# A change to a kernel

A Trainium2 kernel in raw Bass. Each change is traced through the code before it is run; then its result is given, and at the end why.

## The inputs

From the reference program:

~~~python
D_MODEL = 1024
BATCH = 1
SEQ = 256
DEPTH = 1
CHUNK = 64
EPS = 1e-6
GLA_HEADS = 4
GLA_DK = 64
GLA_DV = 128
GLA_GATE_RANK = 16
GLA_GATE_TAU = 16.0
GLA_GATE_BIAS_INIT = 2.0
ATT_HEADS = 8
ATT_DH = 64
N_BACK_CHUNKS = 8
BAND_CHUNKS = N_BACK_CHUNKS + 1
REL_CLIP = 256
MASK_VALUE = -1e30
N_EXPERTS = 32
TOP_K = 4
D_FF = D_MODEL
SWIGLU_ALPHA = 1.702
SWIGLU_LIMIT = 7.0
MOE_BLOCK = 256
GLA_QK_W = GLA_HEADS * GLA_DK
GLA_V_W = GLA_HEADS * GLA_DV
ATT_W = ATT_HEADS * ATT_DH
MIX_W = GLA_V_W + ATT_W
IN_SIZES = (GLA_QK_W, GLA_QK_W, GLA_V_W, GLA_GATE_RANK, GLA_V_W, ATT_W, ATT_W, ATT_W)
IN_W = sum(IN_SIZES)
IN_SPLITS = [int(s) for s in np.cumsum(IN_SIZES)[:-1]]
kernel_name = "hybrid_gla_bandattn_moe_block"
_drawn_inputs = setup_inputs
def setup_inputs(seed: int = 0) -> dict:
    key = jax.random.key(seed)
    ks = jax.random.split(key, 17)
    f32 = jnp.float32
    L, D = DEPTH, D_MODEL
    nrm = lambda k, shape, s: jax.random.normal(k, shape, f32) * s
    return {
        "x": nrm(ks[0], (BATCH, SEQ, D), 1.0),
        "norm1_g": 1.0 + nrm(ks[1], (L, D), 0.02),
        "w_in": nrm(ks[2], (L, D, IN_W), D ** -0.5),
        "gla_gate_up": nrm(ks[3], (L, GLA_GATE_RANK, GLA_QK_W), GLA_GATE_RANK ** -0.5),
        "gla_gate_bias": GLA_GATE_BIAS_INIT + nrm(ks[4], (L, GLA_QK_W), 0.1),
        "gla_norm_g": 1.0 + nrm(ks[5], (L, GLA_DV), 0.02),
        "q_norm_g": 1.0 + nrm(ks[6], (L, ATT_DH), 0.02),
        "k_norm_g": 1.0 + nrm(ks[7], (L, ATT_DH), 0.02),
        "rel_bias": nrm(ks[8], (L, ATT_HEADS, 2 * REL_CLIP + 1), 0.3),
        "w_out": nrm(ks[9], (L, MIX_W, D), MIX_W ** -0.5),
        "norm2_g": 1.0 + nrm(ks[10], (L, D), 0.02),
        "router_w": nrm(ks[11], (L, D, N_EXPERTS), D ** -0.5),
        "router_b": nrm(ks[12], (L, N_EXPERTS), 0.01),
        "moe_w_in": nrm(ks[13], (L, N_EXPERTS, D, 2 * D_FF), D ** -0.5),
        "moe_b_in": nrm(ks[14], (L, N_EXPERTS, 2 * D_FF), 0.01),
        "moe_w_out": nrm(ks[15], (L, N_EXPERTS, D_FF, D), D_FF ** -0.5),
        "moe_b_out": nrm(ks[16], (L, N_EXPERTS, D), 0.01),
    }
def setup_inputs(seed=0):
    import zlib
    import numpy as np
    out = dict(_drawn_inputs(seed))
    spreads = {}
    factors = {'q_norm_g': 3.012,
     'k_norm_g': 8.0,
     'moe_b_in': 8.0,
     'moe_b_out': 8.0,
     'gla_norm_g': 2.912,
     'router_b': 2.815}
    for name, (base, spread) in spreads.items():
        noise = np.random.default_rng([zlib.crc32(name.encode()), seed]).standard_normal(out[name].shape)
        drawn = base * np.exp(spread * noise) if base else spread * noise
        out[name] = __import__('jax').numpy.asarray(drawn.astype(out[name].dtype))
    for name, factor in factors.items():
        out[name] = (out[name] * factor).astype(out[name].dtype)
    return out
~~~

## The kernel

This version passes the check below. Parts that the changes do not touch are left out, as marked.

~~~python
import math
from contextlib import ExitStack
import concourse.bass as bass
from concourse import mybir
P = 128
D = 1024
S = 256
T = S // P
CHUNK = 64
NCH = S // CHUNK
KD = D // P
EPS = 1e-6
GH, GDK, GDV, GRANK, GTAU = 4, 64, 128, 16, 16.0
AH, ADH = 8, 64
REL_CLIP = 256
MASK_VALUE = -1e30
NE, TOPK, F = 32, 4, 1024
ALPHA, LIMIT = 1.702, 7.0
SIG_LIMIT = 1.0 / (1.0 + math.exp(-ALPHA * LIMIT))
GROUP = 512
UNITS = 4
SPLITS = 3
# ... lines 23 to 27 left out
PAIRS = 2
EPI = 2 * PAIRS
ITERS = NE // EPI
SPARE_F = 2048
ROWS_IN, ROWS_OUT = 2, 4
CHUNK_F = ROWS_IN * 2 * F
RING = 8
# ... lines 35 to 48 left out
AX = mybir.AxisListType.X
def build(nc, x, norm1_g, w_in, gla_gate_up, gla_gate_bias, gla_norm_g, q_norm_g, k_norm_g,
          rel_bias, w_out, norm2_g, router_w, router_b, moe_w_in, moe_b_in, moe_w_out,
          moe_b_out, out):
    with ExitStack() as ctx:
        def sb(name, shape, dt=F32):
# ... lines 55 to 60 stand in the diff
        acc = sb("acc", [P, T, D])
        area = sb("area", [P, 15104])
# ... lines 63 to 69 stand in the diff
        slot_iota = sb("slot_iota", [P, SLOTS])
        expert_iota = sb("expert_iota", [P, NE])
        expert_diff = sb("expert_diff", [P, P])
        pair_first = sb("pair_first", [P, NE // 2])
        gains = sb("gains", [P, 19 + KD])
        w_router = sb("w_router", [P, KD, NE])
# ... lines 76 to 82 stand in the diff
        top_idx_f = sb("top_idx_f", [P, T, 8])
        top_exp = sb("top_exp", [P, T, TOPK])
        counts = sb("counts", [1, 64])
        flags = sb("flags", [1, 32], I32)
        def part(base, off, *dims):
            n = 1
            for d in dims:
                n *= d
            v = base[:, off:off + n]
            if len(dims) == 1:
                return v
            names = "abc"[:len(dims)]
            return v.rearrange("p (%s) -> p %s" % (" ".join(names), " ".join(names)),
                               **{c: d for c, d in zip(names, dims)})
# ... lines 97 to 99 left out
        w_high = [split_part(2 * KD * S + i * 2 * GROUP, 2, GROUP) for i in range(SPLITS)]
        w_low = [split_part(2 * KD * S + (SPLITS + i) * 2 * GROUP, 2, GROUP) for i in range(SPLITS)]
# ... lines 102 to 107 stand in the diff
        decay_tok = part(area, o + 1024, T, S)
        k_dec = part(area, o + 1536, T, S)
# ... lines 110 to 112 left out
        out_gate = part(area, o + 5120, T, GROUP)
# ... lines 114 to 119 left out
        spare = ring[:, :, :].rearrange("p s f -> p (s f)")
# ... lines 121 to 126 left out
        square = part(spare, A0 + 11264, 2 * GROUP)
        b_in_raw = part(spare, 5 * SPARE_F, 2 * D)
# ... lines 129 to 151 stand in the diff
        route_tmp = part(area, 15040, T, NE)
        bank = [ctx.enter_context(nc.psum_tensor(f"bank{i}", [P, 512], F32)) for i in range(8)]
        g1_in, g1_turned, g1_ready = map(sem, ("g1_in", "g1_turned", "g1_ready"))
        x_in0, params_in, small_in, rel_in, bias_in = map(sem, ("x_in0", "params_in", "small_in", "rel_in", "bias_in"))
# ... lines 156 to 159 left out
        w_out_full = [sem(f"w_out_full{b}") for b in range(2)]
        extra_full = [sem(f"extra_full{i}") for i in range(EXTRA)]
        ring_full = [sem(f"ring_full{s}") for s in range(RING)]
        piece_full = {c: [sem(f"piece_full{c}_{i}") for i in range(PIECES[c] - 1)] for c in PIECES}
        result_ready = sem("result_ready")
        pool_step, ident_ready, consts_ready, bias_split = map(sem, ("pool_step", "ident_ready", "consts_ready", "bias_split"))
        vec_step, act_step = sem("vec_step"), sem("act_step")
        sq1, root1, rstd1 = map(sem, ("sq1", "root1", "rstd1"))
        router_scaled, low_rank_ready = map(sem, ("router_scaled", "low_rank_ready"))
# ... lines 169 to 173 left out
        lr_psum, lrT_psum, lr_ready, z_psum, abs_z, log_ready = map(sem, ("lr_psum", "lrT_psum", "lr_ready", "z_psum", "abs_z", "log_ready"))
        qk_squared, qk_summed, qk_root, qk_normed = map(sem, ("qk_squared", "qk_summed", "qk_root", "qk_normed"))
        qkT_psum, qkT_ready = map(sem, ("qkT_psum", "qkT_ready"))
        score_psum, score_ready, max_ready, exp_ready, prob_ready = map(
            sem, ("score_psum", "score_ready", "max_ready", "exp_ready", "prob_ready"))
        glaq_psum, glaq_ready = map(sem, ("glaq_psum", "glaq_ready"))
        rev_psum, rev_exp, kdec_ready = map(sem, ("rev_psum", "rev_exp", "kdec_ready"))
        probT_psum, probT_ready = map(sem, ("probT_psum", "probT_ready"))
        u_psum, state_ready = map(sem, ("u_psum", "state_ready"))
        att_psum, att_ready = map(sem, ("att_psum", "att_ready"))
        gate_sig, gla_psum, gla_squared, gla_summed, gla_root, gla_normed = map(
            sem, ("gate_sig", "gla_psum", "gla_squared", "gla_summed", "gla_root", "gla_normed"))
# ... lines 186 to 197 stand in the diff
        lin_clipped, sig_ready, gate_ready, hidden_ready = map(
            sem, ("lin_clipped", "sig_ready", "gate_ready", "hidden_ready"))
        hiddenT_psum, hiddenT_ready, gatherT_psum, gatherT_ready = map(
            sem, ("hiddenT_psum", "hiddenT_ready", "gatherT_psum", "gatherT_ready"))
# ... lines 202 to 207 stand in the diff
            return (rnd - 1) * ITERS + quad
        def all_rounds(eng, run, last=None, more=None):
# ... lines 210 to 213 left out
            eng.wait_ge(flags_ready, 1)
# ... lines 215 to 239 left out
        def _(sp):
# ... lines 241 to 263 left out
            def fill_ring(slot, quad, c):
                fill(ring[:, slot, :], ring_full[slot], quad, c)
            def fill_piece(slot, quad, c, i):
                fill(ring[:, slot, :], ring_full[slot] if i == PIECES[c] - 1 else piece_full[c][i], quad, c, i)
            def fill_extra(i):
                fill(extra[i], extra_full[i], 0, FIRST_EXTRA + i)
# ... lines 270 to 284 left out
            sp.dma_start(area[GRANK:GRANK + 1, o + 6528:o + 6784], gla_gate_bias).then_inc(small_in, 16)
            sp.dma_start(w_router[:, :, :], router_w[0].rearrange("(k p) n -> p k n", p=P)).then_inc(small_in, 16)
# ... lines 287 to 293 left out
            for i in range(3):
                rows = slice(32 * i, 32 * i + 32)
# ... lines 296 to 302 stand in the diff
                sp.wait_ge(w_low_ready, UNITS * (g - 1))
# ... lines 304 to 310 stand in the diff
                fill_ring(slot, 0, slot)
            sp.wait_ge(gla_summed, 2)
# ... lines 313 to 326 stand in the diff
                    if first and FIRST_EXTRA + RING <= c < 2 * RING:
                        continue
                    if static(it, ITERS - 1) and c in PIECES:
                        if c % 2 == 0:
                            sp.wait_ge(chunks_used, it * ITER_CHUNKS + c - RING + 2)
# ... lines 332 to 335 left out
                    sp.wait_ge(chunks_used, it * ITER_CHUNKS + c - RING + 1)
                    fill_ring(c % RING, quad, c)
            def store(n):
                dh, t = divmod(n, 2)
                cols = slice(dh * GROUP, (dh + 1) * GROUP)
# ... lines 341 to 352 left out
        def _(pool):
            steps = [0]
            def step(ins):
                steps[0] += 1
                ins.then_inc(pool_step, 1)
                pool.wait_ge(pool_step, steps[0])
# ... lines 359 to 366 left out
            step(pool.memset(state[:, :, :, :], 0.0))
            step(pool.memset(chunk_of[0:64, 0:1], 1.0))
# ... lines 369 to 376 stand in the diff
            step(pool.iota(expert_iota[:, :], [[1, NE]], base=0, channel_multiplier=0,
                           allow_small_or_imprecise_dtypes=True))
# ... lines 379 to 384 left out
            pool.memset(bias_parts[96:128, :], 0.0).then_inc(consts_ready, 1)
# ... lines 386 to 399 left out
        def _(act):
# ... lines 401 to 476 left out
            def exps(t):
                act.wait_ge(max_ready, t + 1)
                for h in range(AH):
                    ins = act.activation(scores[t][:, h, :], scores[t][:, h, :], ACT.Exp,
                                         bias=stat[:, 8 + 8 * t + h:9 + 8 * t + h],
                                         accum_out=stat[:, 96 + 8 * t + h:97 + 8 * t + h])
# ... lines 483 to 487 left out
            act.activation(k_dec, decay_tok, ACT.Exp, scale=-1.0).then_inc(abs_z, 1)
            act.wait_ge(abs_z, 2)
            act.wait_ge(consts_ready, 1)
            act.activation(decay_tok, k_dec, ACT.Ln, bias=ones[:, 0:1]).then_inc(abs_z, 1)
# ... lines 492 to 496 left out
            act.activation(decay_tok, bank[4][:, :].rearrange("p (t n) -> p t n", t=T), ACT.Exp,
                           scale=1.0 / GTAU).then_inc(rev_exp, 1)
# ... lines 499 to 504 stand in the diff
                act.activation(probT[0][:, 4 * n:4 * n + 4, 0:P],
                               bank[n][:, :].rearrange("p (a b) -> p a b", a=4), ACT.Copy).then_inc(probT_ready, 1)
            act.wait_ge(proj_ready, 12)
            act.wait_ge(bias_split, 1)
            act.activation(out_gate, proj[:, :, 5 * GROUP:6 * GROUP], ACT.Sigmoid).then_inc(gate_sig, 1)
            for n in range(4):
                act.wait_ge(probT_psum, n + 3)
                dst = probT[0][:, 4 * n:4 * n + 4, P:S] if n < 2 else probT[1][:, 4 * (n - 2):4 * (n - 2) + 4, :]
                act.activation(dst, bank[(0, 1, 6, 7)[n]][:, :].rearrange("p (a b) -> p a b", a=4), ACT.Copy)\
# ... lines 514 to 548 stand in the diff
                for a in range(PAIRS):
                    j = it * PAIRS + a
# ... lines 551 to 567 left out
        def _(dve):
            steps = [0]
            def step(ins):
                steps[0] += 1
                ins.then_inc(vec_step, 1)
                dve.wait_ge(vec_step, steps[0])
# ... lines 574 to 669 left out
            dve.scalar_tensor_tensor(log_a, bank[2][:, :].rearrange("p (t n) -> p t n", t=T), 0.0, decay_tok,
                                     ALU.min, ALU.subtract).then_inc(log_ready, 1)
# ... lines 672 to 675 left out
            low_parts(1)
            dve.wait_ge(rev_exp, 1)
# ... lines 678 to 683 stand in the diff
                t, c = divmod(n, 2)
                ub = bank[2 + 2 * c + t]
                for pr in range(2):
                    for b in range(2):
                        rows, cols = slice(64 * b, 64 * b + 64), slice(P * b, P * b + P)
# ... lines 689 to 691 left out
                        else:
                            ins = dve.scalar_tensor_tensor(state[rows, n, pr, cols], state[rows, n - 1, pr, cols],
                                                           stat[rows, 24 + 4 * pr + n:25 + 4 * pr + n], u,
                                                           ALU.mult, ALU.add)
# ... lines 696 to 702 stand in the diff
                                  square[:, t * GROUP:(t + 1) * GROUP].rearrange("p (h d) -> p h d", h=GH),
# ... lines 704 to 709 stand in the diff
                    ins = dve.scalar_tensor_tensor(gla_o[:, t, cols], bank[2 + t][:, cols],
# ... lines 711 to 768 stand in the diff
                                          mask[:, :, :], ALU.add, ALU.mult))
            for r in range(ROUNDS):
                ins = dve.tensor_scalar(slot_of[:, :, r, :], rank, -1.0 - SLOTS * r, None, ALU.add)
# ... lines 772 to 777 stand in the diff
                    dve.tensor_scalar(flags[0:1, flag_column(0, r):flag_column(0, r) + ITERS], counts[0:1, 32:40],
                                      float(SLOTS * r), None, ALU.is_gt)
                step(dve.tensor_reduce(counts[0:1, 40:41], counts[0:1, 32:40], AX, ALU.max))
                dve.tensor_scalar(flags[0:1, 24:25], counts[0:1, 40:41], float(SLOTS), None, ALU.is_gt)\
                    .then_inc(flags_ready, 1)
# ... lines 783 to 796 left out
            def route(j, a, quad, rnd, gated):
                for e in range(2):
                    for t in range(T):
                        n = quad * EPI + 2 * a + e
                        at = slot_of[:, t, rnd, bass.ds(n, 1)]
                        if gated:
                            ins = dve.tensor_scalar(pick_gated[a][:, t, e * SLOTS:(e + 1) * SLOTS], slot_iota[:, :],
# ... lines 804 to 810 stand in the diff
                    dve.wait_ge(pack_psum, 2 * j + n + 1)
                    g = gains[:, G2ROW + 4 * n:G2ROW + 4 * n + 4].unsqueeze(2)
                    dve.tensor_tensor(xeT[a][:, 4 * n:4 * n + 4, :], bank[6 + n][:, :].rearrange("p (c s) -> p c s", c=4),
                                      g.to_broadcast([P, 4, P]), ALU.mult).then_inc(pack_ready, 1)
            def hidden(j):
                for hf in range(2):
# ... lines 817 to 824 left out
                    dve.scalar_tensor_tensor(act_t[:, hf, :], bank[hf][:, :], LIMIT, sig[:, hf, :], ALU.min, ALU.mult)\
                        .then_inc(hidden_ready, 1)
            def combine(j):
                for n in range(4):
                    dh, t = divmod(n, 2)
                    if n:
                        dve.wait_ge(comb_psum, 3 * j + n)
# ... lines 832 to 838 stand in the diff
                if not first:
# ... lines 840 to 863 left out
        def _(pe):
# ... lines 865 to 1002 left out
            for n in range(NCH):
                t, c = divmod(n, 2)
                pe.wait_ge(state_ready, 4 if n == 0 else n + 1)
                for pr in range(2):
                    ins = pe.matmul(bank[2 + t][64 * c:64 * c + 64, pr * S:(pr + 1) * S],
# ... lines 1008 to 1041 stand in the diff
                    ins = pe.transpose(bank[4 + h // 2][:, (h % 2) * S + t * P:(h % 2) * S + (t + 1) * P],
# ... lines 1043 to 1082 stand in the diff
                return extra[c - FIRST_EXTRA] if first and FIRST_EXTRA <= c < RING else ring[:, c % RING, :]
            def row_arrived(it, c, b, count):
# ... lines 1085 to 1092 left out
            def arrived(it, c, first):
                if first and FIRST_EXTRA <= c < RING:
                    pe.wait_ge(extra_full[c - FIRST_EXTRA], 16)
# ... lines 1096 to 1118 stand in the diff
                    if k % (KD // 2) == 0:
                        pe.wait_ge(pack_ready, 2 * j + 1 + 2 * k // KD)
                    rows, b = divmod(k, ROWS_IN)
# ... lines 1122 to 1226 left out
~~~

## The check

Each version is built for the chip and then run in the instruction-level simulator with its race detector on. The run must end, and the outputs must be finite and agree with the reference within bounds. A version can fail by a data race, a semaphore race, a deadlock, NaN or inf, wrong values, a read of memory that it has not written, or a refusal by the build. The simulator fills memory that was never written with NaN and refuses most reads of bytes that still belong to an earlier tile.

## Change 1, to the kernel above

~~~diff
--- before.py
+++ after.py
@@ -55,6 +55,9 @@
             return ctx.enter_context(nc.sbuf_tensor(name, shape, dt))
         def sem(name):
             return ctx.enter_context(nc.semaphore(name))
+        with nc.sbuf_tensor("below_area", [P, RING * CHUNK_F + T * D], F32):
+            with nc.sbuf_tensor("mix_parts", [P, 8192 + KD * S], F32R) as mix_parts:
+                mixes = mix_parts[:, :]
         with nc.sbuf_tensor("split_parts", [P, 5 * SPARE_F], F32R) as split_parts:
             parts = split_parts[:, :]
         ring = sb("ring", [P, RING, CHUNK_F])
@@ -63,7 +66,9 @@
         bias_parts = sb("bias_parts", [P, 3 * D], BF16)
         ident = sb("ident", [P, P])
         later = sb("later", [P, P])
-        before = sb("before", [P, P])
+        earlier = sb("earlier", [P, P], BF16)
+        ones16 = sb("ones16", [P, P], BF16)
+        four_idents = sb("four_idents", [P, NE])
         ones = sb("ones", [P, P])
         chunk_of = sb("chunk_of", [P, 2])
         eps = sb("eps", [P, 1])
@@ -76,7 +81,7 @@
         b_router = sb("b_router", [P, NE])
         stat = sb("stat", [P, 128])
         gates = sb("gates", [P, T, NE])
-        mask = sb("mask", [P, T, NE])
+        mask = sb("mask", [P, T, NE], BF16)
         slot_of = sb("slot_of", [P, T, ROUNDS, NE])
         top_val = sb("top_val", [P, T, 8])
         top_idx = sb("top_idx", [P, T, 8], U32)
@@ -102,6 +107,7 @@
         hT = part(area, 0, KD, S)
         mixT = hT
         proj = part(area, 2048, T, 6 * GROUP)
+        proj_parts = mixes[:, 2048:2048 + T * 6 * GROUP]
         o = 8192
         gla_qT = part(area, o, 2, S)
         log_a = part(area, o + 512, T, S)
@@ -129,23 +135,26 @@
         b_out_raw = part(area, o + 4096, D)
         bias_rest = part(area, o + 5120, D)
         w_buf = [part(spare, (12 + 2 * (g % 2)) * SPARE_F, KD, GROUP) for g in range(6)]
-        w_out_sb = part(spare, 12 * SPARE_F, KD, D)
+        w_out_half = [part(spare, (14 - 2 * i) * SPARE_F, KD // 2, D) for i in range(2)]
+        proj_cols = [(t * 6 + 2 * i) * GROUP for t in range(T) for i in range(3)]
+        mix_high = [part(proj_parts, proj_cols[i], 2, GROUP) for i in range(3)]
+        mix_low = [part(proj_parts, proj_cols[3 + i], 2, GROUP) for i in range(3)]
+        mixT_high = part(mixes, 0, KD, S)
+        mixT_low = part(mixes, o, KD, S)
         extra = [part(area, at, CHUNK_F) for at in (0, 9216)]
         sig = part(area, 1024, 2, GROUP)
         lin_c = part(area, 2048, 2, GROUP)
         act_t = part(area, 3072, 2, GROUP)
-        h2_parts = [part(area, 4096 + 1024 * i, 1024).bitcast(BF16).rearrange("p (t d) -> p t d", t=T)
-                    for i in range(3)]
+        x1 = part(area, 4096, 2, T, GROUP)
         x1T = part(area, 7168, KD, S)
+        logits_T = part(area, 12288, S)
         xeT = [part(area, 7168 + 1024 * i, KD, P) for i in range(PAIRS)]
-        h2_rest = part(area, 9216, D)
-        squares2 = part(area, 10240, 512).bitcast(BF16)
+        squares2 = [part(area, 13376 + i * GROUP // 2, GROUP // 2).bitcast(BF16) for i in range(4)]
         actT = part(area, 9216, KD, P)
         y_sb = part(area, 10240, 2, GROUP)
         gatherT = part(area, 13376, S)
-        pick = [part(area, 13632 + 128 * i, 128).bitcast(BF16).rearrange("p (t s) -> p t s", t=T)
-                for i in range(PAIRS)]
-        pick_gated = [part(area, 13888 + 256 * i, T, P) for i in range(PAIRS)]
+        pick = [part(area, 13632 + 256 * i, T, P) for i in range(PAIRS)]
+        pick_gated = [part(area, 6144 + 256 * i, T, P) for i in range(PAIRS)]
         bias_pick = [part(area, 14400 + 64 * i, 64).bitcast(BF16) for i in range(PAIRS)]
         onehot = part(area, 14528, T * TOPK, NE)
         gated_hot = part(area, 14784, T * TOPK, NE)
@@ -186,12 +195,13 @@
         glaT_psum, glaT_ready = map(sem, ("glaT_psum", "glaT_ready"))
         att_mixed, mix_psum, x1_ready = map(sem, ("att_mixed", "mix_psum", "x1_ready"))
         sq2, root2, rstd2 = map(sem, ("sq2", "root2", "rstd2"))
-        part0_ready, rest_ready, part1_ready, h2_ready = map(
-            sem, ("part0_ready", "rest_ready", "part1_ready", "h2_ready"))
+        mix_high_ready, mix_low_ready, mix_units_used = map(sem, ("mix_high_ready", "mix_low_ready", "mix_units_used"))
+        att_low_ready, gla_low_ready, gate_applied = map(sem, ("att_low_ready", "gla_low_ready", "gate_applied"))
+        sq2_bias, logitT_psum, logitT_ready = map(sem, ("sq2_bias", "logitT_psum", "logitT_ready"))
         x1T_psum, x1T_act, x1T_dve, logit_psum, top_ready, top_expd = map(
             sem, ("x1T_psum", "x1T_act", "x1T_dve", "logit_psum", "top_ready", "top_expd"))
-        mask_ready, rank_psum, slots_ready, flags_ready = map(
-            sem, ("mask_ready", "rank_psum", "slots_ready", "flags_ready"))
+        mask_ready, rank_psum, count_psum, slots_ready, flags_ready = map(
+            sem, ("mask_ready", "rank_psum", "count_psum", "slots_ready", "flags_ready"))
         gated_ready, bias_pick_ready = map(sem, ("gated_ready", "bias_pick_ready"))
         chunks_used, route_ready, pack_psum, pack_ready, hidden_psum = map(
             sem, ("chunks_used", "route_ready", "pack_psum", "pack_ready", "hidden_psum"))
@@ -202,6 +212,10 @@
         y_psum, y_ready, comb_psum, comb_added = map(sem, ("y_psum", "y_ready", "comb_psum", "comb_added"))
         G1, G2, GN, GQ, GK, G2ROW = 0, KD, 2 * KD, 2 * KD + 1, 2 * KD + 2, 2 * KD + 3
         block = ctx.enter_context(nc.Block())
+        MIX_UNITS = ((2, 0), (2, 1), (3, 0), (3, 1), (0, 0), (1, 0), (0, 1), (1, 1))
+        def mix_weights(u):
+            pair, dh = MIX_UNITS[u]
+            return w_out_half[pair // 2][:, 2 * (pair % 2):2 * (pair % 2) + 2, dh * GROUP:(dh + 1) * GROUP]
         def static(it, n):
             return isinstance(it, int) and it == n
         def flag_column(quad, rnd):
@@ -296,7 +310,7 @@
                 sp.dma_start(b_in_raw[rows, :], moe_b_in[0]).then_inc(bias_in, 16)
                 sp.dma_start(b_out_raw[rows, :], moe_b_out[0]).then_inc(bias_in, 16)
             def load_w_out(b):
-                sp.dma_start(w_out_sb[:, 4 * b:4 * b + 4, :],
+                sp.dma_start(w_out_half[b],
                              w_out[0, b * 512:(b + 1) * 512, :].rearrange("(k p) n -> p k n", p=P))\
                     .then_inc(w_out_full[b], 16)
             for g in (AV, GQK, GV, OG):
@@ -304,7 +318,7 @@
                 load_group(g)
             for b in range(2):
                 sp.wait_ge(w_low_ready, UNITS * (GV + b + 1))
-                load_w_out(b)
+                load_w_out(1 - b)
             sp.wait_ge(units_used, UNITS * 6)
             sp.wait_ge(bias_split, 1)
             for slot in range(3):
@@ -313,14 +327,15 @@
             sp.wait_ge(att_psum, 2)
             for slot in range(3, 6):
                 fill_ring(slot, 0, slot)
-            sp.wait_ge(att_mixed, 1)
+            sp.wait_ge(mix_low_ready, 4)
+            fill_ring(6, 0, 6 + RING)
+            sp.wait_ge(mix_units_used, 4)
+            sp.wait_ge(gla_low_ready, 2)
+            fill_extra(1)
+            sp.wait_ge(mix_low_ready, 8)
             fill_ring(7, 0, 7 + RING)
             sp.wait_ge(mix_psum, 4)
             fill_extra(0)
-            fill_ring(6, 0, 6 + RING)
-            sp.wait_ge(glaT_psum, 2)
-            sp.wait_ge(h2_ready, 2)
-            fill_extra(1)
             def run(it, quad, rnd):
                 first = static(it, 0)
                 for c in range(RING if first else 0, ITER_CHUNKS):
@@ -369,8 +384,12 @@
             step(pool.memset(chunk_of[64:128, 1:2], 1.0))
             step(pool.affine_select(out=later[:, :], in_=ones[:, :], compare_op=ALU.is_gt, fill=0.0,
                                     base=0, pattern=[[-1, P]], channel_multiplier=1))
-            step(pool.affine_select(out=before[:, :], in_=ones[:, :], compare_op=ALU.is_gt, fill=0.0,
+            step(pool.affine_select(out=area[:, o:o + P], in_=ones[:, :], compare_op=ALU.is_gt, fill=0.0,
                                     base=0, pattern=[[1, P]], channel_multiplier=-1))
+            step(pool.tensor_copy(earlier[:, :], area[:, o:o + P]))
+            step(pool.tensor_copy(ones16[:, :], ones[:, :]))
+            for i in range(4):
+                step(pool.tensor_copy(four_idents[32 * i:32 * i + 32, :], ident[32 * i:32 * i + 32, 32 * i:32 * i + 32]))
             step(pool.memset(later[64:128, 0:64], 0.0))
             step(pool.iota(slot_iota[:, :], [[1, SLOTS]], base=0, channel_multiplier=0,
                            allow_small_or_imprecise_dtypes=True))
@@ -499,6 +518,15 @@
             act.activation(stat[:, 24:32], bank[5][:, 0:8], ACT.Exp, scale=1.0 / GTAU).then_inc(rev_exp, 1)
             high_parts(1)
             exps(1)
+            mix_units = [0]
+            def mix_high_parts(count):
+                for u in range(mix_units[0], mix_units[0] + count):
+                    if u >= SPLITS:
+                        act.wait_ge(mix_units_used, u - SPLITS + 1)
+                    act.activation(mix_high[u % SPLITS], mix_weights(u), ACT.Copy).then_inc(mix_high_ready, 1)
+                mix_units[0] += count
+            act.wait_ge(w_out_full[1], 16)
+            mix_high_parts(1)
             project_out(OG)
             for n in range(2):
                 act.wait_ge(probT_psum, n + 1)
@@ -514,35 +542,51 @@
                     .then_inc(probT_ready, 1)
             for n in range(2):
                 act.wait_ge(att_psum, n + 1)
-                act.activation(mixT[:, 4 + 2 * n:6 + 2 * n, :], bank[n][:, :].rearrange("p (a b) -> p a b", a=2),
+                act.activation(mixT_high[:, 4 + 2 * n:6 + 2 * n, :], bank[n][:, :].rearrange("p (a b) -> p a b", a=2),
                                ACT.Copy).then_inc(att_ready, 1)
+            act.wait_ge(kdec_ready, 1)
+            mix_high_parts(1)
             for t in range(T):
                 act.wait_ge(gla_psum, t + 1)
                 act.activation(square[:, t * GROUP:(t + 1) * GROUP], bank[2 + t][:, :], ACT.Square)\
                     .then_inc(gla_squared, 1)
+            act.wait_ge(gate_applied, 1)
+            act.wait_ge(u_psum, 4)
+            mix_high_parts(1)
             act.wait_ge(gla_summed, 2)
             act.activation(stat[:, 120:128], stat[:, 112:120], ACT.Sqrt, bias=eps[:, 0:1], scale=1.0 / GDV)\
                 .then_inc(gla_root, 1)
+            mix_high_parts(1)
+            act.wait_ge(w_out_full[0], 16)
+            mix_high_parts(2)
             for n in range(2):
                 act.wait_ge(glaT_psum, n + 1)
-                act.activation(mixT[:, 2 * n:2 * n + 2, :], bank[4 + n][:, :].rearrange("p (a b) -> p a b", a=2),
+                act.activation(mixT_high[:, 2 * n:2 * n + 2, :], bank[4 + n][:, :].rearrange("p (a b) -> p a b", a=2),
                                ACT.Copy, scale=gains[:, GN:GN + 1]).then_inc(glaT_ready, 1)
-            for t in range(T):
-                act.wait_ge(x1_ready, (2, 4)[t])
-                act.activation(squares2, acc[:, t, :], ACT.Square, accum_out=stat[:, t:t + 1]).then_inc(sq2, 1)
-                act.wait_ge(sq2, t + 1)
-                act.activation(stat[:, 2 + t:3 + t], stat[:, t:t + 1], ACT.Sqrt, bias=eps[:, 0:1], scale=1.0 / D)\
-                    .then_inc(root2, 1)
-                act.wait_ge(x1T_psum, 2 * t + 1)
-                act.activation(x1T[:, 0:4, t * P:(t + 1) * P], bank[2 + 2 * t][:, :].rearrange("p (a b) -> p a b", a=4),
-                               ACT.Copy).then_inc(x1T_act, 1)
-                act.wait_ge(rstd2, t + 1)
-                act.activation(h2_parts[0][:, t, :], acc[:, t, :], ACT.Copy, scale=stat[:, t:t + 1])\
-                    .then_inc(part0_ready, 1)
-                act.wait_ge(rest_ready, t + 1)
-                act.activation(h2_parts[1][:, t, :], h2_rest, ACT.Copy).then_inc(part1_ready, 1)
-            for t in range(T):
-                act.wait_ge(top_ready, t + 1)
+            mix_high_parts(2)
+            def squares_of_x1(dh, t, into):
+                act.wait_ge(x1_ready, 2 * dh + t + 1)
+                act.activation(squares2[2 * dh + t], x1[:, dh, t, :], ACT.Square, accum_out=into).then_inc(sq2, 1)
+            def x1_turned(n, t):
+                act.wait_ge(x1T_psum, n)
+                half = (n - 1) // 2
+                act.activation(x1T[:, 4 * half:4 * half + 4, t * P:(t + 1) * P],
+                               bank[2 + 2 * t + half][:, :].rearrange("p (a b) -> p a b", a=4), ACT.Copy).then_inc(x1T_act, 1)
+            act.wait_ge(gla_low_ready, 2)
+            for t in range(T):
+                squares_of_x1(0, t, stat[:, 32 + t:33 + t])
+            for t in range(T):
+                x1_turned(t + 1, t)
+            squares_of_x1(1, 0, stat[:, 34:35])
+            x1_turned(3, 0)
+            squares_of_x1(1, 1, stat[:, 35:36])
+            act.wait_ge(sq2, 4)
+            act.wait_ge(sq2_bias, 1)
+            for t in range(T):
+                act.activation(stat[:, 38 + t:39 + t], stat[:, 34 + t:35 + t], ACT.Sqrt, bias=stat[:, 36 + t:37 + t],
+                               scale=1.0 / D).then_inc(root2, 1)
+            act.wait_ge(top_ready, 1)
+            for t in range(T):
                 act.activation(top_exp[:, t, :], top_val[:, t, 0:TOPK], ACT.Exp, bias=stat[:, 4 + t:5 + t])\
                     .then_inc(top_expd, 1)
             def run(it, quad, rnd):
@@ -678,6 +722,14 @@
             dve.tensor_tensor(k_dec, proj[:, :, GQK * GROUP + 256:GQK * GROUP + 512], decay_tok, ALU.mult)\
                 .then_inc(kdec_ready, 1)
             scale_probs(1)
+            mix_units = [0]
+            def mix_low_parts(count):
+                for u in range(mix_units[0], mix_units[0] + count):
+                    dve.wait_ge(mix_high_ready, u + 1)
+                    dve.tensor_tensor(mix_low[u % SPLITS], mix_weights(u), mix_high[u % SPLITS], ALU.subtract)\
+                        .then_inc(mix_low_ready, 1)
+                mix_units[0] += count
+            mix_low_parts(1)
             dve.wait_ge(u_psum, 4)
             dve.wait_ge(rev_exp, 2)
             for n in range(NCH):
@@ -696,7 +748,12 @@
                 ins.then_inc(state_ready, 1)
                 dve.wait_ge(state_ready, n + 1)
             dve.wait_ge(gate_sig, 1)
-            step(dve.tensor_tensor(out_gate, out_gate, proj[:, :, 5 * GROUP:6 * GROUP], ALU.mult))
+            dve.tensor_tensor(out_gate, out_gate, proj[:, :, 5 * GROUP:6 * GROUP], ALU.mult).then_inc(gate_applied, 1)
+            for n in range(2):
+                dve.wait_ge(att_ready, n + 1)
+                dve.tensor_tensor(mixT_low[:, 4 + 2 * n:6 + 2 * n, :], bank[n][:, :].rearrange("p (a b) -> p a b", a=2),
+                                  mixT_high[:, 4 + 2 * n:6 + 2 * n, :], ALU.subtract).then_inc(att_low_ready, 1)
+            mix_low_parts(1)
             for t in range(T):
                 dve.wait_ge(gla_squared, t + 1)
                 dve.tensor_reduce(stat[:, 112 + 4 * t:116 + 4 * t],
@@ -704,6 +761,8 @@
                                   AX, ALU.add).then_inc(gla_summed, 1)
             dve.wait_ge(gla_root, 1)
             step(dve.reciprocal(stat[:, 120:128], stat[:, 120:128]))
+            mix_low_parts(1)
+            dve.wait_ge(gate_applied, 1)
             for t in range(T):
                 for h in range(GH):
                     cols = slice(h * GDV, (h + 1) * GDV)
@@ -711,58 +770,56 @@
                                                    stat[:, 120 + 4 * t + h:121 + 4 * t + h],
                                                    out_gate[:, t, cols], ALU.mult, ALU.mult)
                 ins.then_inc(gla_normed, 1)
-            def residual(t, dh):
-                dve.wait_ge(mix_psum, 2 * t + dh + 1)
-                v = acc[:, t, dh * GROUP:(dh + 1) * GROUP]
-                dve.tensor_tensor(v, bank[(6, 7, 0, 1)[2 * t + dh]][:, :], v, ALU.add).then_inc(x1_ready, 1)
-            def x1_turned(t):
-                dve.wait_ge(x1T_psum, 2 * t + 2)
-                dve.tensor_copy(x1T[:, 4:8, t * P:(t + 1) * P], bank[3 + 2 * t][:, :].rearrange("p (a b) -> p a b", a=4))\
-                    .then_inc(x1T_dve, 1)
-            def rms(t):
-                dve.wait_ge(root2, t + 1)
-                dve.reciprocal(stat[:, t:t + 1], stat[:, 2 + t:3 + t]).then_inc(rstd2, 1)
-            def split_rest(t):
-                dve.wait_ge(part0_ready, t + 1)
-                dve.scalar_tensor_tensor(h2_rest, acc[:, t, :], stat[:, t:t + 1], h2_parts[0][:, t, :],
-                                         ALU.mult, ALU.subtract).then_inc(rest_ready, 1)
-            def split_last(t):
-                dve.wait_ge(part1_ready, t + 1)
-                dve.tensor_tensor(h2_parts[2][:, t, :], h2_rest, h2_parts[1][:, t, :], ALU.subtract)\
-                    .then_inc(h2_ready, 1)
-            def choose(t):
-                dve.wait_ge(logit_psum, t + 1)
-                logit = route_tmp[:, t, :]
-                step(dve.scalar_tensor_tensor(logit, bank[6 + t][:, 0:NE], stat[:, t:t + 1], b_router[:, :],
-                                              ALU.mult, ALU.add))
-                step(dve.max(top_val[:, t, :], logit))
-                step(dve.max_index(top_idx[:, t, :], top_val[:, t, :], logit))
-                dve.tensor_scalar(stat[:, 4 + t:5 + t], top_val[:, t, 0:1], -1.0, None, ALU.mult).then_inc(top_ready, 1)
-                step(dve.tensor_copy(top_idx_f[:, t, :], top_idx[:, t, :]))
-                step(dve.tensor_tensor(onehot[:, TOPK * t:TOPK * (t + 1), :],
-                                       expert_iota[:, :].unsqueeze(1).to_broadcast([P, TOPK, NE]),
-                                       top_idx_f[:, t, 0:TOPK].unsqueeze(2).to_broadcast([P, TOPK, NE]),
+            mix_low_parts(2)
+            for n in range(2):
+                dve.wait_ge(glaT_ready, n + 1)
+                dve.scalar_tensor_tensor(mixT_low[:, 2 * n:2 * n + 2, :],
+                                         bank[4 + n][:, :].rearrange("p (a b) -> p a b", a=2), gains[:, GN:GN + 1],
+                                         mixT_high[:, 2 * n:2 * n + 2, :], ALU.mult, ALU.subtract).then_inc(gla_low_ready, 1)
+            mix_low_parts(3)
+            def residual(dh, t):
+                dve.wait_ge(mix_psum, 2 if dh == 0 else 3 + t)
+                dve.tensor_tensor(x1[:, dh, t, :], bank[(6, 7, 0, 1)[2 * t + dh]][:, :],
+                                  acc[:, t, dh * GROUP:(dh + 1) * GROUP], ALU.add).then_inc(x1_ready, 1)
+            def choose():
+                dve.wait_ge(logit_psum, 1)
+                for t in range(T):
+                    ins = dve.scalar_tensor_tensor(route_tmp[:, t, :], bank[7][:, t * NE:(t + 1) * NE], stat[:, t:t + 1],
+                                                   b_router[:, :], ALU.mult, ALU.add)
+                step(ins)
+                for t in range(T):
+                    ins = dve.max(top_val[:, t, :], route_tmp[:, t, :])
+                step(ins)
+                for t in range(T):
+                    ins = dve.max_index(top_idx[:, t, :], top_val[:, t, :], route_tmp[:, t, :])
+                step(ins)
+                step(dve.tensor_copy(top_idx_f[:, :, :], top_idx[:, :, :]))
+                step(dve.tensor_tensor(onehot.rearrange("p (t k) e -> p t k e", t=T),
+                                       expert_iota[:, :].unsqueeze(1).unsqueeze(1).to_broadcast([P, T, TOPK, NE]),
+                                       top_idx_f[:, :, 0:TOPK].unsqueeze(3).to_broadcast([P, T, TOPK, NE]),
                                        ALU.is_equal))
-                dve.tensor_reduce(mask[:, t, :], onehot[:, TOPK * t:TOPK * (t + 1), :].rearrange("p k e -> p e k"),
-                                  AX, ALU.add).then_inc(mask_ready, 1)
+                dve.tensor_reduce(mask[:, :, :], onehot.rearrange("p (t k) e -> p t e k", t=T), AX, ALU.max)\
+                    .then_inc(mask_ready, 1)
+                dve.tensor_scalar(stat[:, 4:6], top_val[:, :, 0:1].rearrange("p t o -> p (t o)"), -1.0, None, ALU.mult)\
+                    .then_inc(top_ready, 1)
             def pick_biases(a, quad):
                 dve.tensor_scalar(bias_pick[a], expert_diff[:, :], pair_first[:, bass.ds(quad * PAIRS + a, 1)], None,
                                   ALU.is_equal).then_inc(bias_pick_ready, 1)
-            residual(0, 0)
-            residual(0, 1)
-            residual(1, 0)
-            x1_turned(0)
-            rms(0)
-            split_rest(0)
-            residual(1, 1)
-            split_last(0)
-            x1_turned(1)
-            rms(1)
-            choose(0)
-            split_rest(1)
-            choose(1)
+            for t in range(T):
+                residual(0, t)
+            dve.wait_ge(sq2, 2)
+            dve.tensor_scalar(stat[:, 36:38], stat[:, 32:34], 1.0 / D, EPS, ALU.mult, ALU.add).then_inc(sq2_bias, 1)
             pick_biases(0, 0)
-            split_last(1)
+            for t in range(T):
+                residual(1, t)
+            dve.wait_ge(x1T_psum, 4)
+            dve.tensor_copy(x1T[:, 4:8, P:S], bank[5][:, :].rearrange("p (a b) -> p a b", a=4)).then_inc(x1T_dve, 1)
+            dve.wait_ge(root2, 2)
+            dve.reciprocal(stat[:, 0:2], stat[:, 38:40]).then_inc(rstd2, 1)
+            dve.wait_ge(logitT_psum, 1)
+            dve.tensor_copy(logits_T, bank[6][:, 0:S]).then_inc(logitT_ready, 1)
+            dve.wait_ge(rstd2, 1)
+            choose()
             dve.wait_ge(rank_psum, 1)
             rank = route_tmp
             step(dve.scalar_tensor_tensor(rank, bank[4][:, 0:T * NE].rearrange("p (t e) -> p t e", t=T), 1.0,
@@ -772,6 +829,7 @@
             ins.then_inc(slots_ready, 1)
             dve.wait_ge(slots_ready, 1)
             def find_rounds():
+                dve.wait_ge(count_psum, 1)
                 step(dve.tensor_reduce(counts[0:1, 32:40], bank[5][0:1, 0:NE].rearrange("p (q e) -> p q e", e=EPI),
                                        AX, ALU.max))
                 for r in range(1, ROUNDS):
@@ -804,7 +862,7 @@
                                                     at, gates[:, t, bass.ds(n, 1)], ALU.is_equal, ALU.mult)
                         else:
                             ins = dve.tensor_scalar(pick[a][:, t, e * SLOTS:(e + 1) * SLOTS], slot_iota[:, :],
-                                                    at, None, ALU.is_equal)
+                                                    at, stat[:, t:t + 1], ALU.is_equal, ALU.mult)
                 ins.then_inc(gated_ready if gated else route_ready, 1)
             def packed(j, a, halves=(0, 1)):
                 for n in halves:
@@ -832,7 +890,8 @@
                     else:
                         dve.wait_ge(chunks_used, JOB_CHUNKS * (j + 1))
                     v = acc[:, t, dh * GROUP:(dh + 1) * GROUP]
-                    dve.tensor_tensor(v, bank[4 + n][:, :], v, ALU.add).then_inc(comb_added, 1)
+                    so_far = x1[:, dh, t, :] if static(j, 0) else v
+                    dve.tensor_tensor(v, bank[4 + n][:, :], so_far, ALU.add).then_inc(comb_added, 1)
             def run(it, quad, rnd):
                 j = it * PAIRS
                 first = static(it, 0)
@@ -1008,34 +1067,54 @@
                                     gla_qT[:, pr, n * CHUNK:(n + 1) * CHUNK], state[:, n, pr, :], start=True, stop=True)
                 if c:
                     ins.then_inc(gla_psum, 1)
-            def mix(t, first_k, cols=(0, 1)):
-                for dh in cols:
-                    for k in range(first_k, first_k + 4):
-                        ins = pe.matmul(bank[(6, 7, 0, 1)[2 * t + dh]][:, :], mixT[:, k, t * P:(t + 1) * P],
-                                        w_out_sb[:, k, dh * GROUP:(dh + 1) * GROUP], start=(k == 4), stop=(k == 3))
-                    if first_k == 0:
-                        ins.then_inc(mix_psum, 1)
-                    elif t == 1 and dh == 1:
-                        ins.then_inc(att_mixed, 1)
+            def hidden_bias(j, a, first):
+                pe.wait_ge(bias_pick_ready, j + 1)
+                if first:
+                    pe.wait_ge(bias_split, 1)
+                    pe.wait_ge(x1_ready, 4)
+                    pe.wait_ge(x1T_act, 3)
+                else:
+                    pe.wait_ge(hidden_ready, 2 * j)
+                    pe.wait_ge(gatherT_ready, j)
+                for n in range(4):
+                    pe.matmul(bank[n][:, :], bias_pick[a], bias_parts[:, n * GROUP:(n + 1) * GROUP],
+                              start=True, stop=False, skip_group_check=True)
+            def mix(count):
+                for u in range(mix_units[0], mix_units[0] + count):
+                    pair, dh = MIX_UNITS[u]
+                    pe.wait_ge(mix_low_ready, u + 1)
+                    if u < 4:
+                        pe.wait_ge(att_low_ready, 1 if u == 0 else 2)
+                    else:
+                        pe.wait_ge(gla_low_ready, pair + 1)
+                    high, low = mix_high[u % SPLITS], mix_low[u % SPLITS]
+                    for t in range(T):
+                        for kk in range(2):
+                            k = 2 * pair + kk
+                            for m, w in ((mixT_high, high), (mixT_high, low), (mixT_low, high)):
+                                ins = pe.matmul(bank[(6, 7, 0, 1)[2 * t + dh]][:, :], m[:, k, t * P:(t + 1) * P], w[:, kk, :],
+                                                start=(k == 4 and m is mixT_high and w is high),
+                                                stop=(k == 3 and m is mixT_low))
+                        if pair == 1 and t == 0:
+                            ins.then_inc(mix_psum, 1)
+                    ins.then_inc(mix_psum if pair == 1 else mix_units_used, 1)
+                mix_units[0] += count
             def turn_x1(t, half):
-                pe.wait_ge(x1_ready, 2 * t + half + 1)
-                for k in range(4 * half, 4 * half + 4):
-                    ins = pe.transpose(bank[2 + 2 * t + half][:, (k % 4) * P:(k % 4 + 1) * P],
-                                       acc[:, t, k * P:(k + 1) * P], ident[:, :])
+                pe.wait_ge(x1_ready, 2 * half + t + 1)
+                for k in range(4):
+                    ins = pe.transpose(bank[2 + 2 * t + half][:, k * P:(k + 1) * P],
+                                       x1[:, half, t, k * P:(k + 1) * P], ident[:, :])
                 ins.then_inc(x1T_psum, 1)
-            def logits(t):
-                pe.wait_ge(x1T_act, t + 1)
-                for k in range(KD):
-                    if k == 4:
-                        pe.wait_ge(x1T_dve, t + 1)
-                    ins = pe.matmul(bank[6 + t][:, 0:NE], x1T[:, k, t * P:(t + 1) * P], w_router[:, k, :],
-                                    start=(k == 0), stop=(k == KD - 1))
-                ins.then_inc(logit_psum, 1)
-            pe.wait_ge(w_out_full[0], 16)
-            pe.wait_ge(w_out_full[1], 16)
-            pe.wait_ge(att_ready, 2)
+            def logits(half):
+                for i in range(4):
+                    k = 4 * half + i
+                    ins = pe.matmul(bank[6][32 * i:32 * i + 32, 0:S], w_router[:, k, :], x1T[:, k, :],
+                                    start=(half == 0), stop=(half == 1), skip_group_check=True)
+                if half:
+                    ins.then_inc(logitT_psum, 1)
+            mix_units = [0]
             pe.wait_ge(probT_ready, 6)
-            mix(0, 4)
+            mix(3)
             pe.wait_ge(gla_normed, 2)
             for h in range(GH):
                 for t in range(T):
@@ -1043,40 +1122,44 @@
                                        gla_o[:, t, h * GDV:(h + 1) * GDV], ident[:, :])
                 if h % 2:
                     ins.then_inc(glaT_psum, 1)
-            mix(1, 4)
-            pe.wait_ge(glaT_ready, 2)
-            mix(0, 0)
-            mix(1, 0, (0,))
+            mix(4)
+            pe.wait_ge(gla_low_ready, 2)
             turn_x1(0, 0)
+            turn_x1(1, 0)
+            mix(1)
+            pe.wait_ge(router_scaled, 1)
+            pe.wait_ge(x1T_act, 2)
+            logits(0)
             turn_x1(0, 1)
-            mix(1, 0, (1,))
-            turn_x1(1, 0)
-            pe.wait_ge(router_scaled, 1)
-            logits(0)
             turn_x1(1, 1)
+            pe.wait_ge(x1T_act, 3)
+            pe.wait_ge(x1T_dve, 1)
             logits(1)
-            pe.wait_ge(mask_ready, 2)
-            pe.matmul(bank[5][0:1, 0:NE], ones[:, 0:1], mask[:, 0, :], start=True, stop=False)
-            pe.matmul(bank[5][0:1, 0:NE], ones[:, 0:1], mask[:, 1, :], start=False, stop=True)
-            pe.matmul(bank[4][:, 0:NE], before[:, :], mask[:, 0, :], start=True, stop=True)
-            pe.matmul(bank[4][:, NE:2 * NE], ones[:, :], mask[:, 0, :], start=True, stop=False)
-            pe.matmul(bank[4][:, NE:2 * NE], before[:, :], mask[:, 1, :], start=False, stop=True).then_inc(rank_psum, 1)
+            hidden_bias(0, 0, True)
+            pe.wait_ge(logitT_ready, 1)
+            for t in range(T):
+                ins = pe.matmul(bank[7][:, t * NE:(t + 1) * NE], logits_T[:, t * P:(t + 1) * P], four_idents[:, :],
+                                start=True, stop=True)
+            ins.then_inc(logit_psum, 1)
+            pe.wait_ge(mask_ready, 1)
+            pe.matmul(bank[4][:, 0:NE], earlier[:, :], mask[:, 0, :], start=True, stop=True)
+            pe.matmul(bank[4][:, NE:2 * NE], ones16[:, :], mask[:, 0, :], start=True, stop=False)
+            pe.matmul(bank[4][:, NE:2 * NE], earlier[:, :], mask[:, 1, :], start=False, stop=True).then_inc(rank_psum, 1)
+            pe.matmul(bank[5][0:1, 0:NE], ones16[:, 0:1], mask[:, 0, :], start=True, stop=False)
+            pe.matmul(bank[5][0:1, 0:NE], ones16[:, 0:1], mask[:, 1, :], start=False, stop=True).then_inc(count_psum, 1)
             def pack(j, a, first, halves=(0, 1)):
                 pe.wait_ge(route_ready, j + 1)
-                if first:
-                    pe.wait_ge(h2_ready, 2)
-                elif a == 0:
+                if not first and a == 0:
                     pe.wait_ge(comb_added, 4 * j)
                 for c in range(4 * halves[0], 4 * halves[-1] + 4):
                     rows, b = divmod(c, ROWS_IN)
-                    cols = slice(rows * ROWS_IN * P + b, (rows + 1) * ROWS_IN * P, ROWS_IN)
+                    at = (rows % 2) * ROWS_IN * P + b
                     for t in range(T):
-                        for i in range(3):
-                            ins = pe.matmul(bank[6 + c // 4][:, (c % 4) * P:(c % 4 + 1) * P],
-                                            h2_parts[i][:, t, cols], pick[a][:, t, :],
-                                            start=(t == 0 and i == 0), stop=(t == T - 1 and i == 2))
-                            if a == 1 and c == 0 and t == 0 and i == 0:
-                                ins.then_inc(chunks_used, 1)
+                        ins = pe.matmul(bank[6 + c // 4][:, (c % 4) * P:(c % 4 + 1) * P],
+                                        x1[:, rows // 2, t, at:at + ROWS_IN * P - 1:ROWS_IN], pick[a][:, t, :],
+                                        start=(t == 0), stop=(t == T - 1))
+                        if a == 1 and c == 0 and t == 0:
+                            ins.then_inc(chunks_used, 1)
                     if c % 4 == 3:
                         ins.then_inc(pack_psum, 1)
             def chunk(c, first):
@@ -1096,23 +1179,11 @@
                     return
                 fills = c // RING + (1 if c % RING < FIRST_EXTRA else 0)
                 pe.wait_ge(ring_full[c % RING], it * (16 * (ITER_CHUNKS // RING)) + 16 * fills)
-            def hidden_bias(j, a, first):
-                pe.wait_ge(bias_pick_ready, j + 1)
-                if first:
-                    pe.wait_ge(bias_split, 1)
-                    pe.wait_ge(x1_ready, 4)
-                    pe.wait_ge(x1T_act, 1)
-                    pe.wait_ge(x1T_dve, 1)
-                else:
-                    pe.wait_ge(hidden_ready, 2 * j)
-                    pe.wait_ge(gatherT_ready, j)
-                for n in range(4):
-                    pe.matmul(bank[n][:, :], bias_pick[a], bias_parts[:, n * GROUP:(n + 1) * GROUP],
-                              start=True, stop=False, skip_group_check=True)
             def up(it, j, a, first):
-                hidden_bias(j, a, first)
                 if first:
                     pack(j, 0, True, (0,))
+                else:
+                    hidden_bias(j, a, False)
                 for k in range(KD):
                     if first and k == KD // 2:
                         pack(j, 0, True, (1,))
~~~

### Trace

1. Hunks in order.
- Lines 55-82: temporary `below_area` and `mix_parts` (F32R) give `mixes`. `before` becomes `earlier` and `ones16` (BF16), `four_idents` is new, `mask` becomes BF16.
- Lines 102-151: `proj_parts`, `w_out_half`, `mix_high`, `mix_low`, `mixT_high`, `mixT_low`, `x1`, `logits_T`, four `squares2`, and moved `pick` and `pick_gated`. The `h2_parts` and `h2_rest` views go.
- Semaphores: `mix_high_ready`, `mix_low_ready`, `mix_units_used`, `att_low_ready`, `gla_low_ready`, `gate_applied`, `sq2_bias`, `logitT_*` and `count_psum` come; the part and h2 ones go.
- SP: halves of w_out load in swapped order, and `fill_extra(1)` moves early.
- Pool: constants staged through `area[:, o:o + P]`.
- ACT and DVE: split of w_out into units, low parts of mixT, x1 and statistics, joint `choose`, scaled `pick`, first combine from `x1`.
- PE: `mix` in units, turned logits in bank 6, `hidden_bias` earlier, ranks in banks 4 and 5, `pack` from `x1`.

2. Space. `before` was 512 bytes; `earlier`, `ones16` and `four_idents` take 256+256+128 = 640. `mask` drops from 256 to 128. Net growth is 0. The temporaries reach (32768+2048+10240)*4 = 180224 bytes, below the 208 KiB that the Trainium skill's SBUF page calls usable. `ring` (32768 words) and `acc` (2048) then precede `area`, so `mixes` starts at `area` word 0.

3. Area map in words:
- `mixT_high` 0-2048
- `mix_high[0..2]` 2048, 3072, 4096, each 1024 long
- `mix_low[0..2]` 5120, 6144, 7168
- `mixT_low` 8192-10240
- `x1` 4096-6144
- `x1T` 7168-9216
- `extra[0]` 0-4096
- `extra[1]` 9216-13312
- `logits_T` 12288-12544
- `squares2` 13376-14400

4. Pool: does staging at 8192 hit a live tile? Each instruction passes through `step`, which waits for completion. `gla_qT` is the visible owner; its writer is left out, so this stays open, though ACT's decay path does wait for `consts_ready`.

5. w_out. `load_w_out(1 - b)` with b=0 fills half 1 at word 24576 once `w_low_ready` shows GV, whose `w_buf` was that place if GV is 4. Half 0 follows at 28672 after OG. ACT waits `w_out_full[1]` before unit 0 and `w_out_full[0]` before unit 4, which is where pairs 0 and 1 begin.

6. Unit ring. For u=3, 4, 5, 6, 7, ACT waits `mix_units_used` for 1, 2, 3, 4, 5. Increments come from units 0, 1, 2, 3, 4, 6; units 5 and 7 raise `mix_psum`. The needed old units are 0, 1, 2, 3, 4, so the counts agree. Deadlock? PE `mix(3)` needs `mix_low_ready` 3, made by DVE after `gla_root`, which ACT gives without unit 3. PE then turns gla after `gla_normed`. ACT's units 4 and 5 need units 1 and 2, already done. DVE makes lows 3 and 4, then takes `glaT_ready`, then lows 5 to 7. ACT's unit 7 needs unit 4, which needs only `gla_low_ready` 1 and `mix_low_ready` 5. The chain advances.

7. Overwrites of `proj`. Unit 1 waits `att_psum` 2 and `kdec_ready`; unit 2 waits `gate_applied` and `u_psum` 4. `mixT_low` 4-7 lies on `decay_tok` and `k_dec`; DVE passed `u_psum` 4 before it. `mixT_low` 0-3 lies on `gla_qT`, whose PE reads precede `gla_normed`, hence `glaT_ready`.

8. Banks of mix. Unit 0 writes banks 6 and 0 after `att_low_ready` 1 and `probT_ready` 6; unit 1 writes 7 and 1 after `att_low_ready` 2. Starts fall at k=4 on the high-high product, stops at k=3 on `mixT_low`. `residual(0, t)` waits `mix_psum` 2, when only banks 7 and 1 are still being written. `residual(1, 0)` reads bank 7 at count 3, while t=1 goes to bank 1.

9. Does `x1` overwrite live weights? `x1[0]` lies on `mix_high[2]`, last used by unit 5, complete at `mix_psum` 2. `x1[1]` lies on `mix_low[0]`, last used by unit 6, earlier than unit 7's increment; the Trainium skill's TensorE page says MATMULs complete in program order. `x1T` 4-7 lies on `mixT_low` 0-3, and `x1T_psum` 3 comes after unit 7.

10. Turned x1: counts 1, 2, 3, 4 map to banks 2, 4, 3, 5; ACT computes 2, 4, 3 and DVE names 5. `hidden_bias` waits `x1_ready` 4 and `x1T_act` 3 before banks 0-3. Bank 6's four 32-column tiles each start at half 0 and stop at half 1.

11. SP fills. `fill_ring(6, ...)` after `mix_low_ready` 4 replaces half 1, whose four units are split. `fill_ring(7, ...)` after 8 does the same for half 0. `fill_extra(0)` after `mix_psum` 4 covers 0-4096, last read by unit 7. These are ordered.

12. `fill_extra(1)` follows
`sp.wait_ge(mix_units_used, 4)` and `sp.wait_ge(gla_low_ready, 2)`.
That clears `mixT_low` 4-7, read by units 0-3. What else touches 9216-13312 before the chunk is consumed? `extra` is `part(area, at, CHUNK_F) for at in (0, 9216)` with CHUNK_F = 2*2*1024 = 4096, so it ends at 13312. `logits_T = part(area, 12288, S)` is words 3072-3328 of that chunk.

13. Is the write to `logits_T` ordered against the DMA? DVE does `dve.wait_ge(logitT_psum, 1)` and then `dve.tensor_copy(logits_T, bank[6][:, 0:S])`. `logitT_psum` comes from PE `logits(1)`, behind `x1T_act` 3, `x1T_dve` 1 and `router_scaled`. None of those printed waits counts `extra_full[1]`. PE waits `extra_full[c - FIRST_EXTRA]` only in `arrived`, for weights used after routing. SP in turn waits for nothing from `logitT_psum` or `logit_psum` before the fill. The DMA write and the DVE write are unordered, as are the DMA write and the PE reads `logits_T[:, t * P:(t + 1) * P]`.

14. Could the fill miss those words? `fill` is left out, but `chunk` hands all of `extra[c - FIRST_EXTRA]` to PE as weights, and the view holds 4096 words like a ring slot. If the DMA lands first, DVE replaces 256 weight words per partition in the first job; if it lands later, the logits can be destroyed. The removed `h2_ready` wait had kept this fill behind the scratch users; the new waits do not cover `logits_T`.

15. Remaining places. The square sums use stat 32-35, bias 36-37, roots 38-39, all waited. `mask` is a max over BF16 0/1 values, exact. `onehot` has three free dims. `pack` takes 128 columns by step 2. `so_far` uses `x1` only for j=0, and `pick_gated` starts at 6144, past its end.

16. Weighing: the certain fault is the unordered overlap of `logits_T` with the `extra[1]` fill, present on every schedule because no semaphore joins them. Wrong values would only follow from it. The forecast is that the race detector reports a data race there.

Verdict before the run: it fails with a data race (chance of passing: 5 in 100).

### Result

The version failed with a data race.

~~~text
RaceCondition: Single-core race (core 0)
WRITE(area) without proper synchronization with prior op WRITE(area) that updates extra_full1 to 16, but this WRITE only waited on extra_full1 >= 0. The prior op is SDMA packets on HWDGE queue of SP (qSPDynamicHW) engines 0,1,2,3,4,5,6,7,8,9,10,11,12,13,14,15 (#40 on engine 0).
Prior Instruction I-105 :  SP DMACopy wait:S[gla_low_ready]>=2 out=[dt.float32@area_set+9216:[[15104, 128], [1, 4096]]] in=[dt.float32@in_moe_w_in_dram_set+3670016:[[4096, 128], [1, 4096]]] queue=qSPDynamicHW mode=Copy oob_is_err=True cce_op=AluOpType.bypass single_packet=False ant_dge_precooked=True  update:S[extra_full1]+=16
Current Instruction I-2049 : DVE TensorCopy wait:S[logitT_psum]>=1 out=[dt.float32@area_set+12288:[[15104, 128], [1, 256]]] in=[dt.float32@bank6_set:[[512, 128], [1, 256]]]  update:S[logitT_ready]++1
~~~

## Trying a fix

Step 13 found this. I-105 is the SP fill of `extra[1]` at area 9216, I-2049 the DVE copy into `logits_T` at 12288, with `extra_full1` unwaited. The scratch needs free words: 6656 to 6912 lie between `pick_gated` and `x1T`.

~~~diff
--- before.py
+++ after.py
@@ -148,5 +148,5 @@
         x1 = part(area, 4096, 2, T, GROUP)
         x1T = part(area, 7168, KD, S)
-        logits_T = part(area, 12288, S)
+        logits_T = part(area, 6656, S)
         xeT = [part(area, 7168 + 1024 * i, KD, P) for i in range(PAIRS)]
         squares2 = [part(area, 13376 + i * GROUP // 2, GROUP // 2).bitcast(BF16) for i in range(4)]
~~~

Words 6656 to 6912 last held part of `mix_low[1]`, read by unit 7; `residual(1, 1)` waits `mix_psum` 4 before the copy, so the reuse is ordered. `pick_gated` ends at 6656 and `x1T` starts at 7168; no fill reaches between them. Space and counts stay as they were. What remains is a second fault hidden behind the first, in the turned logits, the bank 6 tiles or a left-out user of those words. Chance of passing: 85 in 100.

The patched version passed the check.

The run confirms that the race is gone and that nothing else in the check fails; the patched version was not run on a chip. The patch cures the fault by removing the overlap, adds no wait, and gives up no part of the change, the early fill included. The other place to mend was the fill: `fill_extra(1)` put last in that sequence behind a wait for `logit_psum` 1, which would give up its early issue.

## Why change 1 failed

The rule comes from the message, and the Trainium skill's DMA page agrees: only the full completion increment shows that a DMA's data has landed. Before the change, `sp.wait_ge(h2_ready, 2)` held this fill behind the scratch users, and no `logits_T` lay there. A chip could be harmed in either order: the copy replaces expert weights, or a DMA landing between the copy and the PE reads overwrites the logits (not run).

The trace in hindsight. Steps 12 and 13 decided it, and both hold.

One detail is false and does not touch the verdict: step 15 calls the values under the max BF16, but `onehot` is a float32 view of `area`; only the result `mask` is BF16, and it holds 0 and 1 exactly.

Step 13's words that PE waits `extra_full` "only in `arrived`" rest partly on the left-out body of `row_arrived`; the message confirms the missing order for the DVE write. Step 4 left the staging at word 8192 open; the patched version keeps it, so the check accepts it, which settles nothing about a chip. Step 5's parity of GV rested on left-out lines. The trace named no second fault, and the run of the patched version showed none.

To carry over. When a prefetch DMA is moved earlier into a shared scratch area, compare its whole word range with every view that is read or written around its issue and until its data has been used, new small scratch included. For each overlap, remove it, or the fill must wait for the view's last use of the shared words, or the view's first write to them must wait for the fill's full completion and for the last read of its data in them. A wait on the completion semaphore alone would not have been enough here, because the copy would still replace expert weights before they are read.
